# Host-side re-tiling of the projection, FFN and expert weights into partition-major DRAM blocks, with matching loads in the kernel

A Trainium2 kernel in Tile, reviewed for correctness before it was run.

## The reference

~~~python
import jax, jax.numpy as jnp
from jax import lax
import numpy as np
D_MODEL = 1024
BATCH = 1
SEQ = 256
DEPTH = 2
CHUNK = 128
EPS = 1e-6
A_GROUPS = 4
A_GROUP_DIM = 128
A_WIDTH = A_GROUPS * A_GROUP_DIM
B_HEADS = 4
B_KEY_DIM = 64
B_VAL_DIM = 128
B_QK_WIDTH = B_HEADS * B_KEY_DIM
B_V_WIDTH = B_HEADS * B_VAL_DIM
B_GATE_RANK = 16
B_GATE_NORMALIZER = 16.0
EVEN_SPLITS = (A_WIDTH, A_WIDTH, B_QK_WIDTH, B_QK_WIDTH, B_GATE_RANK, B_V_WIDTH, B_V_WIDTH)
EVEN_IN = sum(EVEN_SPLITS)
EVEN_MIX_WIDTH = A_WIDTH + B_V_WIDTH
C_HEADS = 16
C_HEAD_DIM = 64
C_WIDTH = C_HEADS * C_HEAD_DIM
ODD_SPLITS = (C_WIDTH, C_WIDTH, C_WIDTH, C_WIDTH, C_HEADS)
ODD_IN = sum(ODD_SPLITS)
D_FF_DENSE = 2816
N_EXPERTS = 8
TOP_K = 2
D_FF_EXPERT = 3584
N_EVEN = (DEPTH + 1) // 2
N_ODD = DEPTH // 2
kernel_name = "hybrid_gmlp_gla_fox_moe_trunk"
def _split(z, sizes):
    idx = np.cumsum(np.array(sizes))[:-1].tolist()
    return jnp.split(z, idx, axis=-1)
def rmsnorm(x, g):
    xf = x.astype(jnp.float32)
    y = xf * lax.rsqrt(jnp.mean(xf * xf, axis=-1, keepdims=True) + EPS)
    return (y * g.astype(jnp.float32)).astype(x.dtype)
def layernorm(x, g, b):
    xf = x.astype(jnp.float32)
    mu = jnp.mean(xf, axis=-1, keepdims=True)
    xc = xf - mu
    y = xc * lax.rsqrt(jnp.mean(xc * xc, axis=-1, keepdims=True) + EPS)
    return (y * g.astype(jnp.float32) + b.astype(jnp.float32)).astype(x.dtype)
def swiglu(h, w1, w3, w2):
    return (jax.nn.silu(h @ w1) * (h @ w3)) @ w2
def chunk_spatial_gating(u, v, w_s, b_s):
    bsz, seq, _ = u.shape
    n = seq // CHUNK
    mask = jnp.tril(jnp.ones((CHUNK, CHUNK), dtype=bool))
    w = jnp.where(mask[None], w_s, jnp.zeros_like(w_s))
    v5 = v.reshape(bsz, n, CHUNK, A_GROUPS, A_GROUP_DIM)
    mixed = jnp.einsum('gts,bnsgd->bntgd', w, v5) + b_s.T[None, None, :, :, None]
    return (u.reshape(bsz, n, CHUNK, A_GROUPS, A_GROUP_DIM) * mixed).reshape(bsz, seq, A_WIDTH)
def gla_chunked(q, k, v, log_a):
    bsz, seq, nh, dk = q.shape
    dv = v.shape[-1]
    n = seq // CHUNK
    def to_chunks(t):
        return jnp.swapaxes(t.reshape(bsz, n, CHUNK, nh, t.shape[-1]), 0, 1)
    g = jnp.cumsum(log_a.astype(jnp.float32).reshape(bsz, n, CHUNK, nh, dk), axis=2)
    g = jnp.swapaxes(g, 0, 1)
    causal = jnp.tril(jnp.ones((CHUNK, CHUNK), dtype=bool))
    def step(state, inp):
        qc, kc, vc, gc = inp
        qf = qc.astype(jnp.float32)
        kf = kc.astype(jnp.float32)
        vf = vc.astype(jnp.float32)
        o_inter = jnp.einsum('bthk,bhkv->bthv', qf * jnp.exp(gc), state)
        diff = gc[:, :, None] - gc[:, None, :]
        diff = jnp.where(causal[None, :, :, None, None], diff, -jnp.inf)
        attn = jnp.einsum('bthk,bshk,btshk->btsh', qf, kf, jnp.exp(diff))
        o_intra = jnp.einsum('btsh,bshv->bthv', attn, vf)
        g_last = gc[:, -1]
        k_dec = kf * jnp.exp(g_last[:, None] - gc)
        new_state = jnp.exp(g_last)[..., None] * state + jnp.einsum('bshk,bshv->bhkv', k_dec, vf)
        return new_state, o_inter + o_intra
    state0 = jnp.zeros((bsz, nh, dk, dv), jnp.float32)
    _, out = lax.scan(step, state0, (to_chunks(q), to_chunks(k), to_chunks(v), g))
    return jnp.swapaxes(out, 0, 1).reshape(bsz, seq, nh, dv).astype(v.dtype)
def forgetting_attention(q, k, v, log_f):
    bsz, seq, nh, hd = q.shape
    n = seq // CHUNK
    scale = hd ** -0.5
    c = jnp.cumsum(log_f, axis=1)
    c_key = jnp.swapaxes(c, 1, 2)
    q_blocks = jnp.swapaxes(q.reshape(bsz, n, CHUNK, nh, hd), 0, 1)
    c_blocks = jnp.swapaxes(c.reshape(bsz, n, CHUNK, nh), 0, 1)
    s_pos = jnp.arange(seq)
    def block(args):
        qb, cb, bi = args
        logits = jnp.einsum('bthd,bshd->bhts', qb, k).astype(jnp.float32) * scale
        logits = logits + jnp.swapaxes(cb, 1, 2)[..., None] - c_key[:, :, None, :]
        t_pos = bi * CHUNK + jnp.arange(CHUNK)
        mask = s_pos[None, :] <= t_pos[:, None]
        logits = jnp.where(mask[None, None], logits, -jnp.inf)
        p = jax.nn.softmax(logits, axis=-1)
        return jnp.einsum('bhts,bshd->bthd', p.astype(v.dtype), v)
    out = lax.map(block, (q_blocks, c_blocks, jnp.arange(n)))
    return jnp.swapaxes(out, 0, 1).reshape(bsz, seq, nh * hd)
def mixer_even(h, w_in, gate_up, gate_bias, w_s, b_s, ln_g, ln_b, head_g, w_o):
    bsz, seq, _ = h.shape
    z = h @ w_in
    u, v, q, k, g_lr, vb, og = _split(z, EVEN_SPLITS)
    u = jax.nn.gelu(u)
    v = layernorm(jax.nn.gelu(v), ln_g, ln_b)
    a_out = chunk_spatial_gating(u, v, w_s, b_s)
    gate_logit = (g_lr @ gate_up + gate_bias).astype(jnp.float32)
    log_a = jax.nn.log_sigmoid(gate_logit) / B_GATE_NORMALIZER
    qh = q.reshape(bsz, seq, B_HEADS, B_KEY_DIM) * (B_KEY_DIM ** -0.5)
    kh = k.reshape(bsz, seq, B_HEADS, B_KEY_DIM)
    vh = vb.reshape(bsz, seq, B_HEADS, B_VAL_DIM)
    o = gla_chunked(qh, kh, vh, log_a.reshape(bsz, seq, B_HEADS, B_KEY_DIM))
    o = rmsnorm(o, head_g) * jax.nn.silu(og.reshape(bsz, seq, B_HEADS, B_VAL_DIM))
    b_out = o.reshape(bsz, seq, B_V_WIDTH)
    return jnp.concatenate([a_out, b_out], axis=-1) @ w_o
def mixer_odd(h, w_in, forget_bias, q_g, k_g, w_o):
    bsz, seq, _ = h.shape
    z = h @ w_in
    q, k, v, og, f = _split(z, ODD_SPLITS)
    q = rmsnorm(q.reshape(bsz, seq, C_HEADS, C_HEAD_DIM), q_g)
    k = rmsnorm(k.reshape(bsz, seq, C_HEADS, C_HEAD_DIM), k_g)
    v = v.reshape(bsz, seq, C_HEADS, C_HEAD_DIM)
    log_f = jax.nn.log_sigmoid(f.astype(jnp.float32) + forget_bias.astype(jnp.float32))
    o = forgetting_attention(q, k, v, log_f)
    o = o * jax.nn.sigmoid(og)
    return o @ w_o
def moe_swiglu(h, router, w1, w3, w2):
    logits = (h @ router).astype(jnp.float32)
    top_vals, top_idx = lax.top_k(logits, TOP_K)
    top_w = jax.nn.softmax(top_vals, axis=-1)
    gates = jnp.sum(jax.nn.one_hot(top_idx, N_EXPERTS, dtype=jnp.float32) * top_w[..., None], axis=-2)
    gates = gates.astype(h.dtype)
    out = jnp.zeros_like(h)
    for e in range(N_EXPERTS):
        out = out + gates[..., e:e + 1] * swiglu(h, w1[e], w3[e], w2[e])
    return out
def setup_inputs(seed: int = 0) -> dict:
    key = jax.random.key(seed)
    ks = iter(jax.random.split(key, 32))
    f32 = jnp.float32
    def nrm(shape, scale):
        return jax.random.normal(next(ks), shape, f32) * scale
    def gain(shape):
        return 1.0 + 0.05 * jax.random.normal(next(ks), shape, f32)
    d = D_MODEL
    return {
        "x": jax.random.normal(next(ks), (BATCH, SEQ, d), f32),
        "even_norm_mix": gain((N_EVEN, d)),
        "even_w_in": nrm((N_EVEN, d, EVEN_IN), d ** -0.5),
        "even_gate_up": nrm((N_EVEN, B_GATE_RANK, B_QK_WIDTH), B_GATE_RANK ** -0.5),
        "even_gate_bias": nrm((N_EVEN, B_QK_WIDTH), 0.1),
        "even_w_s": nrm((N_EVEN, A_GROUPS, CHUNK, CHUNK), CHUNK ** -0.5),
        "even_b_s": 1.0 + 0.1 * jax.random.normal(next(ks), (N_EVEN, A_GROUPS, CHUNK), f32),
        "even_ln_g": gain((N_EVEN, A_WIDTH)),
        "even_ln_b": nrm((N_EVEN, A_WIDTH), 0.02),
        "even_head_g": gain((N_EVEN, B_HEADS, B_VAL_DIM)),
        "even_w_o": nrm((N_EVEN, EVEN_MIX_WIDTH, d), EVEN_MIX_WIDTH ** -0.5),
        "even_norm_ffn": gain((N_EVEN, d)),
        "even_ffn_w1": nrm((N_EVEN, d, D_FF_DENSE), d ** -0.5),
        "even_ffn_w3": nrm((N_EVEN, d, D_FF_DENSE), d ** -0.5),
        "even_ffn_w2": nrm((N_EVEN, D_FF_DENSE, d), D_FF_DENSE ** -0.5),
        "odd_norm_mix": gain((N_ODD, d)),
        "odd_w_in": nrm((N_ODD, d, ODD_IN), d ** -0.5),
        "odd_forget_bias": 2.0 + 0.5 * jax.random.normal(next(ks), (N_ODD, C_HEADS), f32),
        "odd_q_g": gain((N_ODD, C_HEAD_DIM)),
        "odd_k_g": gain((N_ODD, C_HEAD_DIM)),
        "odd_w_o": nrm((N_ODD, C_WIDTH, d), C_WIDTH ** -0.5),
        "odd_norm_ffn": gain((N_ODD, d)),
        "odd_router": nrm((N_ODD, d, N_EXPERTS), d ** -0.5),
        "odd_exp_w1": nrm((N_ODD, N_EXPERTS, d, D_FF_EXPERT), d ** -0.5),
        "odd_exp_w3": nrm((N_ODD, N_EXPERTS, d, D_FF_EXPERT), d ** -0.5),
        "odd_exp_w2": nrm((N_ODD, N_EXPERTS, D_FF_EXPERT, d), D_FF_EXPERT ** -0.5),
        "final_norm": gain((d,)),
    }
def reference(x, even_norm_mix, even_w_in, even_gate_up, even_gate_bias, even_w_s, even_b_s,
              even_ln_g, even_ln_b, even_head_g, even_w_o, even_norm_ffn, even_ffn_w1,
              even_ffn_w3, even_ffn_w2, odd_norm_mix, odd_w_in, odd_forget_bias, odd_q_g,
              odd_k_g, odd_w_o, odd_norm_ffn, odd_router, odd_exp_w1, odd_exp_w3,
              odd_exp_w2, final_norm):
    for i in range(DEPTH):
        j = i // 2
        if i % 2 == 0:
            h = rmsnorm(x, even_norm_mix[j])
            x = x + mixer_even(h, even_w_in[j], even_gate_up[j], even_gate_bias[j], even_w_s[j],
                               even_b_s[j], even_ln_g[j], even_ln_b[j], even_head_g[j], even_w_o[j])
            h = rmsnorm(x, even_norm_ffn[j])
            x = x + swiglu(h, even_ffn_w1[j], even_ffn_w3[j], even_ffn_w2[j])
        else:
            h = rmsnorm(x, odd_norm_mix[j])
            x = x + mixer_odd(h, odd_w_in[j], odd_forget_bias[j], odd_q_g[j], odd_k_g[j], odd_w_o[j])
            h = rmsnorm(x, odd_norm_ffn[j])
            x = x + moe_swiglu(h, odd_router[j], odd_exp_w1[j], odd_exp_w3[j], odd_exp_w2[j])
    return rmsnorm(x, final_norm)
_drawn_inputs = setup_inputs
def setup_inputs(seed=0):
    import zlib
    import numpy as np
    out = dict(_drawn_inputs(seed))
    spreads = {}
    factors = {'even_ln_b': 3.491, 'odd_q_g': 4.599, 'odd_k_g': 4.676}
    for name, (base, spread) in spreads.items():
        noise = np.random.default_rng([zlib.crc32(name.encode()), seed]).standard_normal(out[name].shape)
        drawn = base * np.exp(spread * noise) if base else spread * noise
        out[name] = __import__('jax').numpy.asarray(drawn.astype(out[name].dtype))
    for name, factor in factors.items():
        out[name] = (out[name] * factor).astype(out[name].dtype)
    return out
~~~

## The kernel before

This version passed the check below.

Parts that the change does not touch are left out, as marked.

~~~python
import numpy as np
from contextlib import ExitStack
import concourse.bass as bass
import concourse.tile as tile
from concourse import mybir
from concourse.bass import ds
F32 = mybir.dt.float32
F32R = mybir.dt.float32r
BF16 = mybir.dt.bfloat16
U32 = mybir.dt.uint32
I32 = mybir.dt.int32
AF = mybir.ActivationFunctionType
OP = mybir.AluOpType
AX = mybir.AxisListType
D = 1024
EPS = 1e-6
RAW_A, RAW_B, SPB = 5, 9, 4
SP_EVEN, SP_FFN = 1, 1
ND = 4
LATE = (12, 3)
AT = 7
FL = 9
RAW_ORDER = (7, 0, 2, 1, 3, 6, 4, 5, 8)
LEVELS = (64, 32, 16, 8, 4, 2, 1)
C_TRI, C_STRICT, C_ONES, C_IOTA, C_EI, C_N = 0, 128, 256, 384, 512, 520
E_U, E_LM, E_N = 0, 1152, 1152 + 448
def shape_constants():
    c = np.zeros((128, C_N), np.float32)
    v = np.zeros((128, E_N), np.float32)
    p = np.arange(128)[:, None]
    t = np.arange(128)[None, :]
    c[:, C_TRI:C_TRI + 128] = p <= t
    c[:, C_STRICT:C_STRICT + 128] = p < t
    c[:, C_ONES:C_ONES + 128] = 1.0
    u = np.zeros((9, 128, 128), np.float32)
    for i, m in enumerate(LEVELS):
        b = (t // (2 * m)) * 2 * m + m - 1
        u[i if i < 4 else i + 1] = np.where(t > b, (p > b) & (p <= t), (p > t) & (p <= b))
        s = p
        r = np.arange(64)[None, :]
        tt = (r // m) * 2 * m + m + r % m
        v[:, E_LM + 64 * i:E_LM + 64 * i + 64] = (s // (2 * m) == tt // (2 * m)) & (s % (2 * m) < m)
    u[4] = p > t
    u[8] = p <= t
    v[:, E_U:E_U + 1152] = np.transpose(u, (1, 0, 2)).reshape(128, 1152) / 16.0
    c[:, C_IOTA:C_IOTA + 128] = t + 1
    c[:, C_EI:C_EI + 8] = np.arange(8)[None]
    return c, v
def body(tc, A, out):
    nc = tc.nc
    V, S, T, G = nc.vector, nc.scalar, nc.tensor, nc.gpsimd
    ctx = ExitStack()
    with ctx:
        perm = ctx.enter_context(tc.tile_pool(name="perm", bufs=1))
        rawp = ctx.enter_context(tc.tile_pool(name="rawp", bufs=RAW_A))
        sp = ctx.enter_context(tc.tile_pool(name="sp", bufs=SPB))
        sm = ctx.enter_context(tc.tile_pool(name="sm", bufs=2))
        psum = ctx.enter_context(tc.tile_pool(name="psum", bufs=1, space=bass.MemoryType.PSUM))
        def P_mm():
            return psum.tile([128, 512], F32, name="mm", tag="mm", bufs=4)
        def P_tr():
            return psum.tile([128, 512], F32, name="tr", tag="tr", bufs=2)
        def P_y():
            return psum.tile([128, 512], F32, name="y", tag="y", bufs=2)
        big = ctx.enter_context(tc.tile_pool(name="big", bufs=1))
        x = perm.tile([128, 2, D], F32, name="x")
        xsrc = A["x"].rearrange("o (a p) d -> p (o a) d", p=128)
        ident = perm.tile([128, 128], F32, name="ident")
# ... lines 69 to 71 left out
        nhalf = perm.tile([128, 16], F32, name="nhalf")
        G.memset(nhalf, -0.5)
        cst = perm.tile([128, C_N], F32, name="cst")
        rr = perm.tile([128, 8, 8], F32, name="rr")
        small = perm.tile([128, 3], F32, name="small")
# ... lines 77 to 79 left out
        ones = cst[:, C_ONES:C_ONES + 128]
        def bcast(ap, n):
            return bass.AP(tensor=ap.tensor, offset=ap.offset, ap=[[0, 128], [1, n]])
        def gain(ap, eng=None):
            g = sm.tile([128, D], F32, name="gain", tag="gain", bufs=1)
            (eng or nc.gpsimd).dma_start(g, bcast(ap, D))
            return g
        gains = []
        class Slot:
            def __init__(self, pool, tag):
                self.pool, self.tag = pool, tag
            def tile(self, shape, dtype, name, tag):
                return self.pool.tile(shape, dtype, name=name, tag=self.tag)
        raws = [rawp] * RAW_A
        count, once = [0], {}
        def raw_tile(k, n):
# ... lines 96 to 99 left out
            r = src.tile([128, 2048], F32, name="raw", tag="raw")
            return r[:, :k * n].rearrange("p (k n) -> p k n", k=k)
        def load(ap, fine=False):
            k, n = ap.shape[1], ap.shape[2]
            step = min(k, 2048 // n)
            res = []
            for k0 in range(0, k, step):
                r = raw_tile(step, n)
                m = 1 if fine else step
                for j in range(0, step, m):
                    nc.sync.dma_start(r[:, j:j + m], ap[:, k0 + j:k0 + j + m])
                res.append(r)
            return res
        def whole():
            return tuple(sp.tile([128, 1024], F32R, name=n, tag=n) for n in ("wh", "wl"))
        def extra(pool, tag):
            def pair():
                t = pool.tile([128, 2, 1024], F32R, name="w", tag=tag)
# ... lines 118 to 126 left out
        def split(rs):
            res = []
            for r in rs:
                k, n = r.shape[1], r.shape[2]
                step = min(k, 1024 // n)
                for k0 in range(0, k, step):
# ... lines 133 to 141 left out
        def q(op, /, *a, **k):
            with ExitStack() as st:
                for i in queue.values():
                    st.enter_context(tc.issue_after(i))
                r = op(*a, **k)
            queue[r.ins.engine] = r.ins
            return r
        def mm3(ps, a, w, start, stop):
            T.matmul(ps, a[0], w[0], start=start, stop=False)
            T.matmul(ps, a[0], w[1], start=False, stop=False)
            T.matmul(ps, a[1], w[0], start=False, stop=stop)
        def wcols(ap, c0, n):
            return ap[:, c0:c0 + n].rearrange("(k p) n -> p k n", p=128)
        def rstd_of(ss, n, scale):
            m = sm.tile([128, 16], F32, name="m", tag="ms")
            V.tensor_scalar(m[:, :n], ss, scale, EPS, op0=OP.mult, op1=OP.add)
            r = sm.tile([128, 16], F32, name="r", tag="rstd")
            G.tensor_tensor(r[:, :n], m[:, :n], nhalf[:, :n], op=OP.pow)
            return r
        def rstd_log(ss, n, scale):
            m = sm.tile([128, 16], F32, name="m", tag="ms")[:, :n]
            V.tensor_scalar(m, ss, scale, EPS, op0=OP.mult, op1=OP.add)
            r = sm.tile([128, 16], F32, name="r", tag="rstd")
            y = r[:, :n]
            S.activation(y, m, AF.Ln)
            S.activation(y, y, AF.Exp, scale=-0.5)
            t = sm.tile([128, 16], F32, name="t", tag="rt")[:, :n]
# ... lines 169 to 181 left out
        def rms(tt, g, after=None, h=None):
            if h is None:
                h = sm.tile([128, D], F32, name="h", tag="h")
            ss = sm.tile([128, 1], F32, name="ss", tag="ss")
# ... lines 186 to 195 left out
        def first_norm(mx, src, wsrc):
            g1 = mx.tile([1, D], F32, name="g1")
            one = mx.tile([1, 128], F32, name="one")
# ... lines 199 to 203 left out
            hT = tuple(perm.tile([128, 8, 256], F32R, name=n, tag=n) for n in ("hTh", "hTl"))
            h = [sm.tile([128, D], F32, name="h", tag="h") for _ in range(2)]
            ss = sm.tile([128, 2], F32, name="ss", tag="ss2")
# ... lines 207 to 265 left out
        def norm_T(g):
            hh = perm.tile([128, 8, 256], F32R, name="hTh", tag="hTh")
            hl = perm.tile([128, 8, 256], F32R, name="hTl", tag="hTl")
# ... lines 269 to 280 left out
        def proj_g(aT, src, sink, n=512, tt_outer=False):
            w = split(load(src))
            K = len(w)
# ... lines 284 to 327 left out
        def logsig(pool, dst, z, n, bias=0.0):
            p = z.shape[0]
            a = pool.tile([p, n], F32, name="lsa") if hasattr(pool, "tile") else pool[:, 0]
            S.activation(a, z, AF.Abs, bias=bias)
# ... lines 332 to 335 left out
            else:
                b = pool[:, 1]
                V.tensor_scalar(b, z, bias, 0.0, op0=OP.add, op1=OP.min)
                V.tensor_sub(dst, b, a)
        def add_x(tt, c0, n, ps):
            V.tensor_add(x[:, tt, c0:c0 + n], x[:, tt, c0:c0 + n], ps)
        def out_proj(mixT, src, norm):
            for c in range(2):
                g = proj_g(mixT, wcols(src, c * 512, 512),
                           lambda tt, ps, c=c: add_x(tt, c * 512, 512, ps), tt_outer=True)
                for i, _ in enumerate(g):
                    if c == 1 and i == AT:
                        next(norm)
            return next(norm, None)
        last_silu = None
        def gated(ps1, ps3, n, pool=None):
            nonlocal last_silu
            s1 = (pool or sm).tile([128, 512], F32, name="s1", tag="s1", bufs=2)[:, :n]
            last_silu = S.activation(s1, ps1, AF.Silu)
            V.tensor_mul(s1, ps3, s1)
            return s1
        def dense_ffn(aT, fp, norm):
            w1, w3, w2 = (A[f"even_ffn_w{i}"][0] for i in (1, 3, 2))
            F = w1.shape[1]
            fs = [(0, F % 512)] * (F % 512 > 0) + [(f0, 512) for f0 in range(F % 512, F, 512)]
            def turn(s1, n):
                res = []
                for tt in range(2):
                    fh = fp.tile([128, 4, 128], F32R, name="fh", tag="fh", bufs=2)
                    fl = fp.tile([128, 4, 128], F32R, name="fl", tag="fl", bufs=2)
                    to_T(s1[tt], n // 128, fh, fl, 0)
                    res.append((fh, fl))
                return res
            def down(f0, n, fT, norm=None):
                w = split(load(w2[f0:f0 + n].rearrange("(k p) n -> p k n", p=128)))
                K = n // 128
                for tt in range(2):
                    y = [P_y(), P_y()]
                    for k in range(K):
                        for c in range(2):
                            mm3(y[c], (fT[tt][0][:, k], fT[tt][1][:, k]),
                                tuple(q[:, c * 512:(c + 1) * 512] for q in w[k]), k == 0, k == K - 1)
                    for c in range(2):
                        add_x(tt, c * 512, 512, y[c])
                    if norm is not None:
                        hT = next(norm)
                return hT if norm is not None else None
            prev = None
            for i, (f0, n) in enumerate(fs):
                p1, p3 = {}, {}
                g1 = proj_g(aT, wcols(w1, f0, n), p1.__setitem__, n, tt_outer=i == 0)
                g3 = proj_g(aT, wcols(w3, f0, n), p3.__setitem__, n, tt_outer=i == 0)
                for _ in range(9 if i else 8):
                    next(g1)
                if i == 0:
                    for _ in range(8):
                        next(g3)
                if prev is not None:
                    fT = turn(prev[0], prev[2])
                drain(g1)
                if prev is not None:
                    down(prev[1], prev[2], fT)
                drain(g3)
                prev = ([gated(p1[tt], p3[tt], n, fp) for tt in range(2)], f0, n)
            return down(prev[1], prev[2], turn(prev[0], prev[2]), norm)
        def even_mixer(mx):
            win = A["even_w_in"][0]
            glT = mx.tile([32, 256], F32, name="glT")
            V.memset(glT, 1.0)
            hT, pg = first_norm(mx, A["even_norm_mix"], wcols(win, 1536, 128))
            V.tensor_copy(glT[0:16], pg[0:16])
            rq = load(wcols(win, 1024, 512))
            gu = mx.tile([17, 256], F32, name="gu")
            nc.sync.dma_start(gu[0:16], A["even_gate_up"][0])
            nc.sync.dma_start(gu[16:17], A["even_gate_bias"])
            cse = mx.tile([128, E_N], F32, name="cse", tag="cse")
            nc.sync.dma_start(cse, A["cse"])
            lng = mx.tile([128, 512], F32, name="lng")
            nc.sync.dma_start(lng, bcast(A["even_ln_g"], 512))
            lnb = mx.tile([128, 512], F32, name="lnb")
            nc.sync.dma_start(lnb, bcast(A["even_ln_b"], 512))
            ws = mx.tile([128, 4, 128], F32, name="ws")
            bs = mx.tile([128, 4, 128], F32, name="bs")
            hg = mx.tile([128, 512], F32, name="hg")
            qT = mx.tile([128, 2, 256], F32, name="qT")
            kT = mx.tile([128, 2, 256], F32, name="kT")
# ... lines 422 to 429 left out
            lah = mx.tile([128, 2, 256], F32R, name="lah")
            lal = mx.tile([128, 2, 256], F32R, name="lal")
# ... lines 432 to 435 left out
            la = mx.tile([128, 512], F32, name="la")
# ... lines 437 to 439 left out
            um = mx.tile([128, 9, 128], F32R, name="um", tag="um")
            S.activation(um, cse[:, E_U:E_U + 1152].rearrange("p (u t) -> p u t", u=9), AF.Copy)
            lmask = mx.tile([128, 7, 64], I32, name="lmask")
# ... lines 443 to 451 left out
            vb = mx.tile([128, 2, 512], F32, name="vb")
            aT = mx.tile([128, 2, 2, 2, 128], F32, name="aT")
            st = mx.tile([128, 2, 256], F32, name="state")
            sog = mx.tile([128, 2, 512], F32, name="sog")
            vn = mx.tile([128, 2, 512], F32, name="vn")
            po, ro = {}, {}
            def linear_attention():
                E0 = big.tile([128, 4, 2, 2, 128], F32, name="E0", tag="b0")
                E1 = big.tile([128, 3, 2, 2, 128], F32, name="E1", tag="b1")
                KD = mx.tile([128, 2, 128], F32, name="KD")
                CU = mx.tile([128, 2, 128], F32, name="CU")
# ... lines 463 to 498 left out
                kd = mx.tile([128, 256], F32, name="kd")
                V.tensor_copy(kd, pt[:, :256])
                yield 1
                for i, m in enumerate(LEVELS):
                    W = mx.tile([128, 2, 2, 128], F32, name="W", tag="W", bufs=2)
                    def lv(ap):
                        return ap.rearrange("p a (n w m) -> p (a n) w m", w=2, m=m)
                    Wv = lv(W.rearrange("p a c t -> p a (c t)"))
                    Ev = lv((E0[:, i] if i < 4 else E1[:, i - 4]).rearrange("p a c t -> p a (c t)"))
# ... lines 508 to 532 left out
                for p in range(2):
                    for par in range(2):
                        sl = slice(par * 64, (par + 1) * 64)
                        V.tensor_copy(st[sl, p, par * 128:(par + 1) * 128],
                                      pst[sl, p * 256 + par * 128:p * 256 + (par + 1) * 128])
                while (1, "mix") not in ro:
                    yield 1
                for c in range(2):
# ... lines 541 to 550 left out
                    sq = sm.tile([128, 512], F32, name="sqo", tag="h")
                    S.activation(sq, po[c], AF.Square)
                    ss = sm.tile([128, 4], F32, name="sso", tag="sso")
# ... lines 554 to 556 left out
            def sink_v(tt, ps):
                gv = sm.tile([128, 512], F32, name="gv", tag="s1", bufs=2)
                S.activation(gv, ps, AF.Gelu_apprx_tanh)
                sta = sm.tile([128, 6], F32, name="sta", tag="st")
                V.bn_stats(sta, gv)
                mv = sm.tile([128, 2], F32, name="mv", tag="mv")
# ... lines 563 to 570 left out
            uT = mx.tile([128, 4, 256], F32, name="uT", tag="cse")
            mix = {}
            def spatial():
                mix["h"] = big.tile([128, 8, 256], F32R, name="mTh", tag="b0")
                mix["l"] = big.tile([128, 8, 256], F32R, name="mTl", tag="b1")
                for c in range(2):
# ... lines 577 to 580 left out
                    a = sm.tile([128, 4, 128], F32, name="a", tag="s1", bufs=2)
                    V.tensor_add(a, pm.rearrange("p (g t) -> p g t", g=4), bs)
                    V.tensor_mul(a, a, uT[:, :, c * 128:(c + 1) * 128])
                    dh, dl = (mix[q][:, 0:4, c * 128:(c + 1) * 128] for q in "hl")
                    S.activation(dh, a, AF.Copy)
                    V.tensor_sub(dl, a, dh.bitcast(F32))
                    ro[c, "mix"] = True
            def sink_og(tt, ps):
                S.activation(sog[:, tt], ps, AF.Silu)
                V.tensor_mul(sog[:, tt], sog[:, tt], hg)
            def mains():
                yield proj_g(hT, wcols(win, 512, 512), sink_v)
                G.affine_select(ws, ws, pattern=[[0, 4], [1, 128]], base=0, channel_multiplier=-1,
                                compare_op=OP.is_ge, fill=0.0)
                yield proj_g(hT, wcols(win, 1552, 512), sink_vb)
                yield proj_T_g(hT, load(wcols(win, 0, 512)),
                               lambda j, ps: S.activation(uT[:, j], ps, AF.Gelu_apprx_tanh))
                og = proj_g(hT, wcols(win, 2064, 512), sink_og, tt_outer=True)
                for i in range(2):
                    next(og)
                spatial()
                yield og
            weave(mains(), linear_attention())
            for c in range(2):
                ob = sm.tile([128, 512], F32, name="ob", tag="s1", bufs=2)
                for h in range(4):
                    V.scalar_tensor_tensor(ob[:, h * 128:(h + 1) * 128], po[c][:, h * 128:(h + 1) * 128],
                                           ro[c][:, h:h + 1], sog[:, c, h * 128:(h + 1) * 128],
                                           op0=OP.mult, op1=OP.mult)
                to_T(ob, 4, mix["h"][:, :, c * 128:(c + 1) * 128], mix["l"][:, :, c * 128:(c + 1) * 128], 4)
            return lambda norm: out_proj((mix["h"], mix["l"]), A["even_w_o"][0], norm)
        def odd_mixer(hT, mx, slots, dram):
            win = A["odd_w_in"][0]
            fr = raw_tile(8, 128)
            V.memset(fr, 0.0)
            nc.gpsimd.dma_start(fr[:, :, 0:16], wcols(win, 4096, 16))
            gk = mx.tile([128, 1], F32, name="gk")
            V.tensor_scalar(gk, small[:, 0:1], small[:, 1:2], 0.125, op0=OP.mult, op1=OP.mult)
            gains.append(gain(A["odd_norm_ffn"]))
            qT = big.tile([128, 8, 256], F32, name="fqT", tag="b0")
            kT = big.tile([128, 8, 256], F32, name="fkT", tag="b1")
            scaled = []
            def sink_qk(dst, scale, c):
                def f(tt, ps):
                    sq = sm.tile([128, 512], F32, name="sqh", tag="h")
                    S.activation(sq, ps, AF.Square)
                    ss = sm.tile([128, 8], F32, name="ssh", tag="sso")
                    V.tensor_reduce(ss, sq.rearrange("p (h d) -> p h d", h=8), axis=AX.X, op=OP.add)
                    r = rstd_log(ss, 8, 1.0 / 64)
                    n = sm.tile([128, 512], F32, name="qn", tag="s1", bufs=2)
# ... lines 631 to 644 left out
                return f
            proj(hT, wcols(win, 0, 512), sink_qk(qT, None, 0), tt_outer=True)
            tmp = slots[7].tile([128, 2048], F32, name="tmp", tag="raw")
            lsp = tmp[0:16, 0:1024].rearrange("p (a t) -> p a t", a=4)
            lfT, cT = lsp[:, 0], lsp[:, 1]
            lf, cn = (tmp[:, 1024 + 32 * i:1056 + 32 * i].rearrange("p (a h) -> p a h", a=2) for i in range(2))
            proj_T(hT, [fr], lambda j, ps: logsig(lsp[:, 2:4], lfT, ps[0:16], 256, small[0:16, 2:3]), nb=1)
            pt = P_tr()
            for tt in range(2):
# ... lines 654 to 666 left out
            cd = dram.tile([16, 256], F32, name="cd")
            nc.gpsimd.dma_start(cd, cT)
            CB1 = [slots[i].tile([128, 8, 256], F32, name="CB1", tag="raw") for i in range(2)]
            CB0 = slots[2].tile([128, 2, 8, 128], F32, name="CB0", tag="raw")
            for i in range(2):
                nc.gpsimd.dma_start(CB1[i], cd[None, i * 8:i * 8 + 8, :].to_broadcast([128, 8, 256]))
            def bias(i):
                hs = slice(i * 8, i * 8 + 8)
                V.tensor_sub(CB0[:, i], cn[:, 0, hs, None].to_broadcast([128, 8, 128]), CB1[i][:, :, 0:128])
                V.tensor_sub(CB1[i], cn[:, 1, hs, None].to_broadcast([128, 8, 256]), CB1[i])
                for cb in (CB0[:, i], CB1[i][:, :, 128:256]):
                    G.affine_select(cb, cb, pattern=[[0, 8], [-1, 128]], base=0, channel_multiplier=1,
                                    compare_op=OP.is_ge, fill=-3.0e38)
            proj(hT, wcols(win, 1024, 512), sink_qk(kT, gk[:, 0:1], 0))
            with tc.issue_after(scaled[-1]):
                bias(0)
            v = slots[3].tile([128, 2, D], F32, name="v", tag="raw")
            def sink_vv(c):
                return lambda tt, ps: S.activation(v[:, tt, c * 512:(c + 1) * 512], ps, AF.Copy)
            proj(hT, wcols(win, 2048, 512), sink_vv(0))
            rs = mx.tile([128, 2, 16], F32, name="rs", tag="sel")
            oall = slots[4].tile([128, 2, D], F32, name="oall", tag="raw")
            lp = slots[6].tile([128, 4, 512], F32, name="lp", tag="raw")
            turns = [0, 0]
            def scores(tt, hs):
# ... lines 692 to 700 left out
                mx_ = sm.tile([128, 4], F32, name="mx", tag="mx")
# ... lines 702 to 705 left out
                nm = sm.tile([128, 4], F32, name="nm", tag="nm")
# ... lines 707 to 726 left out
            def attention(tt, hb, h0):
# ... lines 728 to 744 left out
                if h0 + 2 * nh == hb * 8 + 8:
                    ri = sm.tile([128, 8], F32, name="ri", tag="ri")
                    V.reciprocal(ri, rs[:, tt, hb * 8:hb * 8 + 8])
                    V.tensor_mul(oall[:, tt, hb * 512:(hb + 1) * 512].rearrange("p (h d) -> p h d", h=8),
                                 po.rearrange("p (h d) -> p h d", h=8),
                                 ri[:, :, None].to_broadcast([128, 8, 64]))
            weave([proj_g(hT, wcols(win, 512, 512), sink_qk(qT, None, 1))], attention(0, 0, 0))
            weave([proj_g(hT, wcols(win, 1536, 512), sink_qk(kT, gk[:, 0:1], 1))], attention(1, 0, 0))
            bias(1)
            weave([proj_g(hT, wcols(win, 2560, 512), sink_vv(1))], attention(1, 0, 4))
            og = slots[5].tile([128, 2, D], F32, name="og", tag="raw")
            def sink_og(c):
                return lambda tt, ps: V.tensor_copy(og[:, tt, c * 512:(c + 1) * 512], ps)
            def finish(tt):
                S.activation(og[:, tt], og[:, tt], AF.Sigmoid)
                for c in range(2):
                    o = og[:, tt, c * 512:(c + 1) * 512]
                    V.tensor_mul(o, oall[:, tt, c * 512:(c + 1) * 512], o)
                    to_T(o, 4, mh[:, :, tt * 128:(tt + 1) * 128], ml[:, :, tt * 128:(tt + 1) * 128], 4 * c)
            weave([proj_g(hT, wcols(win, 3072, 512), sink_og(0))], attention(0, 1, 8))
            last = proj_g(hT, wcols(win, 3584, 512), sink_og(1), tt_outer=True)
            def head():
                for _ in range(8):
                    next(last)
                    yield
            weave([head()], attention(1, 1, 8))
            weave([last], attention(1, 1, 12))
            mh = big.tile([128, 8, 256], F32R, name="fmh", tag="b0")
            ml = big.tile([128, 8, 256], F32R, name="fml", tag="b1")
            for tt in range(2):
                finish(tt)
            return lambda: out_proj((mh, ml), A["odd_w_o"][0], iter([None, None]))
        def moe(mp):
            ew1, ew3, ew2 = (A[f"odd_exp_w{i}"][0] for i in (1, 3, 2))
            FC = ew1.shape[2] // 512
            def w_of(e, f):
                return (wcols(ew1[e], f * 512, 512), wcols(ew3[e], f * 512, 512),
                        ew2[e, f * 512:(f + 1) * 512].rearrange("(k p) n -> p k n", p=128))
            cb = cst[:, C_TRI:C_TRI + 128].bitcast(BF16)
            V.tensor_copy(cb, cst[:, C_STRICT:C_STRICT + 256])
            rw = sm.tile([128, 8, 16], F32R, name="rw", tag="s1", bufs=2)
            S.activation(rw[:, :, 0:8], rr, AF.Copy)
            V.tensor_sub(rw[:, :, 8:16], rr, rw[:, :, 0:8].bitcast(F32))
            hn = [sm.tile([128, D], F32, name="hn", tag="h") for _ in range(2)]
            iota_e = cst[:, C_EI:C_EI + 8]
            lg = mp.tile([128, 2, 8], F32, name="lgt")
            v8 = mp.tile([128, 2, 8], F32, name="v8")
            i8 = mp.tile([128, 2, 8], U32, name="i8")
            f8 = mp.tile([128, 2, 2], F32, name="f8")
            oh = mp.tile([128, 2, 8], F32, name="oh")
            mask = mp.tile([128, 2, 8], F32, name="mask")
            maskb = mp.tile([128, 2, 8], BF16, name="maskb")
            pos = mp.tile([128, 2, 8], F32, name="pos")
# ... lines 798 to 801 left out
            hT = (perm.tile([128, 8, 256], F32R, name="hTh", tag="hTh"),
                  perm.tile([128, 8, 256], F32R, name="hTl", tag="hTl"))
            ss = mp.tile([128, 2, 2], F32, name="ss2")
            rs = mp.tile([128, 2], F32, name="rs2")
            pt, pl = {}, {}
            w1 = []
            def half(c):
                return slice(c * 512, (c + 1) * 512)
# ... lines 810 to 833 left out
            def hi_w(i):
                wh = sp.tile([128, 1024], F32R, name="wh", tag="wh").rearrange("p (k n) -> p k n", k=2)
                wl = sp.tile([128, 1024], F32R, name="wl", tag="wl").rearrange("p (k n) -> p k n", k=2)
                q(S.activation, wh, l1[i // 2][:, (i % 2) * 2:(i % 2) * 2 + 2], AF.Copy)
                w1.append((wh, wl))
            def lo_w(i):
                for j in range(2):
                    q(V.tensor_sub, w1[i][1][:, j], l1[i // 2][:, (i % 2) * 2 + j], w1[i][0][:, j].bitcast(F32))
            def route(tt, c):
                if c == 0:
# ... lines 844 to 875 left out
            def dense(tt, i):
                if i == 0:
                    pl["d", tt] = P_mm()
                for k in range(ND):
                    a, w = tsl(hT, k, tt), [v[:, k % 2] for v in w1[k // 2]]
                    q(T.matmul, pl["d", tt], a[i == 1], w[i == 2], start=i + k == 0,
                      stop=i == 2 and k == ND - 1)
# ... lines 883 to 891 left out
            ex = mp.tile([128, 2], F32, name="ex")
# ... lines 893 to 895 left out
            sel0 = mp.tile([128, 2, 128], F32R, name="sel", tag="sel")
# ... lines 897 to 912 left out
            fs = big.tile([128, 2, 512], F32, name="fs", tag="b0")
# ... lines 914 to 921 left out
            xb = (perm.tile([128, 8, 256], F32R, name="xbh", tag="hTh"),
                  perm.tile([128, 8, 256], F32R, name="xbl", tag="hTl"))
# ... lines 924 to 927 left out
            def gates():
                w1 = mp.tile([128, 2], F32, name="w1")
                q(V.tensor_scalar, w1, ex, 1.0, None, op0=OP.add)
                q(V.reciprocal, w1, w1)
                q(V.tensor_mul, ex, ex, w1)
                gt = mp.tile([128, 2, 8], F32, name="gt")
                q(V.tensor_sub, gt, mask, oh)
                q(V.tensor_mul, gt, gt, ex[:, :, None].to_broadcast([128, 2, 8]))
                for tt in range(2):
                    q(V.scalar_tensor_tensor, gt[:, tt], oh[:, tt], w1[:, tt:tt + 1], gt[:, tt],
                      op0=OP.mult, op1=OP.add)
                q(S.activation, gs[:, :, :, 0], gt, AF.Copy)
# ... lines 940 to 943 left out
                cmax = mp.tile([128, 1], F32, name="cmax")
                q(V.tensor_reduce, cmax, pc, axis=AX.X, op=OP.max)
                q(V.tensor_copy, cint, cmax)
            gs = mp.tile([128, 2, 8, 2], F32R, name="gs")
            cint = mp.tile([128, 1], I32, name="cint")
            hp, xps = [], []
            def part(tt):
                if tt:
                    hi = sm.tile([128, D], F32R, name="hi", tag="h")
                    lo = mp.tile([128, D], F32R, name="lo")
                else:
                    t = mp.tile([128, 2, D], F32R, name="hl", tag="hl")
# ... lines 956 to 961 left out
            def gather(posms, iota, par):
                n = len(posms)
                sel = mp.tile([128, 2, 256], F32R, name="sel", tag="sel")
# ... lines 965 to 970 left out
                if n == 2 and not xps:
                    xps.append(sm.tile([128, 8, 128], F32, name="xp", tag="h"))
# ... lines 973 to 996 left out
            def back(sel, gate, res):
# ... lines 998 to 1003 left out
                sT = mp.tile([128, 256], F32R, name="sT", tag="sT", bufs=2)
                q(S.activation, sT, pb[:, 0:256], AF.Copy)
                gv = mp.tile([128, 1], F32, name="gv1", tag="gv1", bufs=2)
# ... lines 1007 to 1009 left out
            def scatter(y, sT, gv):
                yb = big.tile([128, 2, D], F32R, name="yb", tag="b0")
# ... lines 1012 to 1025 left out
            def experts(es, w_of, posm, gate, iota, first=False):
                steps = [(e, f) for e in es for f in range(FC)]
                n = len(steps)
                seq = []
# ... lines 1030 to 1036 left out
                def ahead():
                    while state["split"] < min(len(seq), state["mm"] + (
# ... lines 1039 to 1043 left out
                        src = raw[kind, st][j // 2]
                        m = src.shape[1] // 2
                        src = src[:, (j % 2) * m:(j % 2 + 1) * m]
                        wh = sp.tile([128, 1024], F32R, name="wh", tag="wh").rearrange("p (k n) -> p k n", k=m)
                        wl = sp.tile([128, 1024], F32R, name="wl", tag="wl").rearrange("p (k n) -> p k n", k=m)
# ... lines 1049 to 1051 left out
                def quarter(kind, st, j, ps, a, start, stop):
                    wh, wl = wq.pop((kind, st, j))
                    if kind == "B":
                        prods = [(c, j, w[:, 0, half(c)], i) for w, i in ((wh, 0), (wl, 0), (wh, 1))
                                 for c in range(2)]
                        if stop:
                            prods.sort(key=lambda t: t[0])
                    else:
                        prods = ([(0, 2 * j + m, wh[:, m], i) for m in range(2) for i in range(2)] +
# ... lines 1061 to 1066 left out
                if first:
                    for j in range(4):
                        wq["A", 0, j] = w1[j]
                    raw["C", 0] = l3
                    state["split"] = 4
# ... lines 1072 to 1075 left out
                else:
                    nxt = [r for r in gather([posm(es[0])], iota, 0)][-1]
                    ahead()
                prev, side, pick, y = None, iter(()), None, None
                for i in range(n + 1):
                    def downs(st, fT):
# ... lines 1082 to 1085 left out
                        for j in range(4):
                            quarter("B", st, j, y, fT, f == 0 and j == 0, f == FC - 1 and j == 3)
                            yield j
                            ahead()
                        if f == FC - 1 and st < n - 1:
                            side = scatter(y, *prev[1][0])
                    if i == n:
# ... lines 1093 to 1098 left out
                    for j in range(4):
                        if first and i == 0 and j < ND // 2:
                            if j:
                                ahead()
                                continue
                            for tt in range(2):
                                q(T.matmul, p1, sel0[:, tt].bitcast(F32), fs[:, tt], start=tt == 0,
                                  stop=False)
                            state["mm"] += ND // 2
                            continue
                        quarter("A", i, j, [p1], cur, j == 0, j == 3)
                        if j == 2 and prev is not None:
                            fT = turn(prev[0])
                        ahead()
                        if f == 2 and j == 0 and cur[3] is not None:
                            other = second(cur[2], cur[3], (i // FC + 1) % 2)
                        if f in (2, 3) and j == 0 and cur[3] is not None:
                            nxt = next(other)
                    s1 = sm.tile([128, 512], F32, name="s1", tag="s1", bufs=2)
# ... lines 1118 to 1121 left out
                    for j in range(4):
# ... lines 1123 to 1128 left out
                        if j < 2:
# ... lines 1130 to 1132 left out
                            if f == 3:
                                if j == 0:
                                    rear = back(cur[2][0], gate(e), bk)
                                next(rear)
                        if e != es[-1] and i // FC % 2 == 0:
                            if f == FC - 3 and j == 0:
                                nx = es[es.index(e) + 1:][:2]
                                pick = gather([posm(v) for v in nx], iota, 1)
# ... lines 1141 to 1147 left out
                    if i == n - 1:
                        for j in downs(i - 1, fT):
                            if j == 1:
                                fT = turn(s1, [b[:, 0:4] for b in side_of((i // FC + 1) % 2)])
                if first:
                    close(y, *prev[1][0])
                else:
                    drain(scatter(y, *prev[1][0]))
            def turn(s1, dst=None):
                if dst is None:
                    t = sm.tile([128, 2, 4, 128], F32R, name="fT", tag="gain", bufs=1)
# ... lines 1159 to 1166 left out
            def close(y, sT, gv):
# ... lines 1168 to 1170 left out
                yb = big.tile([128, 2, D], F32R, name="yb", tag="b0")
# ... lines 1172 to 1190 left out
                put(0, 0); put(0, 1); rstd(1); put(1, 0); put(1, 1)
            experts(list(range(8)), w_of, lambda e: pos[:, :, e:e + 1], lambda e: gs[:, :, e], iota, True)
            over = nc.values_load(cint[0:1, 0:1], min_val=0, max_val=256)
            with tc.If(over > 128):
                iota2 = cst[:, C_ONES:C_ONES + 128]
                V.tensor_scalar(iota2, iota, 128.0, None, op0=OP.add)
                with tc.For_i(0, 8, 1) as ei:
                    queue.clear()
                    pe = mp.tile([128, 2, 1], F32, name="pe")
                    V.tensor_scalar(pe, pos[:, :, ds(ei, 1)], 1.0, None, op0=OP.mult)
                    ge = mp.tile([128, 2, 2], F32R, name="ge")
                    V.tensor_scalar(ge, gs[:, :, ds(ei, 1)].rearrange("p a e n -> p a (e n)").bitcast(F32),
                                    1.0, None, op0=OP.mult)
                    def w_dyn(e, f):
                        a1, a3 = (w[ds(ei, 1), :, f * 512:(f + 1) * 512].rearrange(
                            "e (k p) n -> p (e k) n", p=128) for w in (ew1, ew3))
                        return a1, a3, ew2[ds(ei, 1), f * 512:(f + 1) * 512].rearrange(
                            "e (k p) n -> p (e k) n", p=128)
                    experts([0], w_dyn, lambda e: pe, lambda e: ge, iota2)
                final()
        osrc = out.rearrange("o (a p) d -> p (o a) d", p=128)
        def final():
            g = raw_tile(1, D)[:, 0]
            nc.sync.dma_start(g, bcast(A["final_norm"], D))
            hf = raw_tile(2, D)
            after = None
            for tt in range(2):
                for c, h, after in rms(tt, g, after, hf[:, tt]):
                    cs = slice(c * 512, (c + 1) * 512)
                    nc.sync.dma_start(osrc[:, tt, cs], h[:, cs])
        with tc.tile_pool(name="mx", bufs=1) as mx:
            phase(*[extra(mx, f"w{i}") for i in range(SP_EVEN)])
            out_even = even_mixer(mx)
        with tc.tile_pool(name="fp", bufs=1) as fp:
# ... lines 1225 to 1228 left out
        with tc.tile_pool(name="mp", bufs=1) as mp, tc.tile_pool(name="rawq", bufs=1) as rawq, \
                tc.tile_pool(name="dram", bufs=1, space=bass.MemoryType.DRAM) as dram:
# ... lines 1231 to 1239 left out
            once[5] = Slot(mp, "hl")
            moe(mp)
def kernel(**inputs):
    import concourse.bacc as _bacc
    from concourse.bass_utils import run_bass_kernel_spmd as _run
    nc = _bacc.Bacc("TRN2", target_bir_lowering=False, num_devices=1,
                     dynamic_dma_scratch_size=2048)
    arrays, aps = {}, {}
    for n, a in inputs.items():
        if n == "even_w_s":
            n, a = "w_s_T", np.transpose(a[0], (0, 2, 1))
        arrays[n] = np.ascontiguousarray(a)
    small = np.zeros((128, 3), np.float32)
    small[:, 0] = np.tile(inputs["odd_q_g"][0], 2)
    small[:, 1] = np.tile(inputs["odd_k_g"][0], 2)
    small[0:16, 2] = inputs["odd_forget_bias"][0]
    arrays["small"] = small
    arrays["cst"], arrays["cse"] = shape_constants()
    for n, a in arrays.items():
        aps[n] = nc.dram_tensor(n, a.shape, F32, kind="ExternalInput").ap()
    for n in ("even_b_s", "even_head_g"):
        aps[n] = aps[n].rearrange("o a b -> o (a b)")
    aps["final_norm"] = aps["final_norm"].rearrange("(o d) -> o d", o=1)
    o = nc.dram_tensor("out", (1, 256, 1024), F32, kind="ExternalOutput").ap()
    with tile.TileContext(nc) as tc:
        body(tc, aps, o)
    r = _run(nc, [arrays], core_ids=[0])
    return r.results[0]["out"]
~~~

## The change

The weights that are read in column blocks are cut and reordered on the host, so that each block is stored as 128 partition rows, each holding its k-tiles side by side. `wcols` then names a ready-made DRAM tensor, and the expert weights become `(expert, block, partition, row)` arrays. Each load of these weights can then read one long contiguous run per partition instead of many short rows. The on-chip tiles, their shapes and all arithmetic stay as they were.

~~~diff
--- before.py
+++ after.py
@@ -23,8 +23,19 @@
 RAW_ORDER = (7, 0, 2, 1, 3, 6, 4, 5, 8)
 LEVELS = (64, 32, 16, 8, 4, 2, 1)
 C_TRI, C_STRICT, C_ONES, C_IOTA, C_EI, C_N = 0, 128, 256, 384, 512, 520
 E_U, E_LM, E_N = 0, 1152, 1152 + 448
+CHUNKS = {
+    "even_w_in": ((1536, 128), (1024, 512), (512, 512), (1552, 512), (0, 512), (2064, 512)),
+    "even_w_o": ((0, 512), (512, 512)),
+    "even_ffn_w1": ((0, 256),) + tuple((c, 512) for c in range(256, 2816, 512)),
+    "even_ffn_w3": ((0, 256),) + tuple((c, 512) for c in range(256, 2816, 512)),
+    "odd_w_in": tuple((c, 512) for c in range(0, 4096, 512)),
+    "odd_w_o": ((0, 512), (512, 512)),
+}
+def tiled(a):
+    k, n = a.shape[0] // 128, a.shape[1]
+    return a.reshape(k, 128, n).transpose(1, 0, 2).reshape(128, k * n)
 def shape_constants():
     c = np.zeros((128, C_N), np.float32)
     v = np.zeros((128, E_N), np.float32)
     p = np.arange(128)[:, None]
@@ -149,10 +160,10 @@
         def mm3(ps, a, w, start, stop):
             T.matmul(ps, a[0], w[0], start=start, stop=False)
             T.matmul(ps, a[0], w[1], start=False, stop=False)
             T.matmul(ps, a[1], w[0], start=False, stop=stop)
-        def wcols(ap, c0, n):
-            return ap[:, c0:c0 + n].rearrange("(k p) n -> p k n", p=128)
+        def wcols(name, c0, n):
+            return A[f"{name}_{c0}"].rearrange("p (k n) -> p k n", n=n)
         def rstd_of(ss, n, scale):
             m = sm.tile([128, 16], F32, name="m", tag="ms")
             V.tensor_scalar(m[:, :n], ss, scale, EPS, op0=OP.mult, op1=OP.add)
             r = sm.tile([128, 16], F32, name="r", tag="rstd")
@@ -354,10 +365,10 @@
             last_silu = S.activation(s1, ps1, AF.Silu)
             V.tensor_mul(s1, ps3, s1)
             return s1
         def dense_ffn(aT, fp, norm):
-            w1, w3, w2 = (A[f"even_ffn_w{i}"][0] for i in (1, 3, 2))
-            F = w1.shape[1]
+            w1, w3, w2 = "even_ffn_w1", "even_ffn_w3", A["even_ffn_w2"][0]
+            F = w2.shape[0]
             fs = [(0, F % 512)] * (F % 512 > 0) + [(f0, 512) for f0 in range(F % 512, F, 512)]
             def turn(s1, n):
                 res = []
                 for tt in range(2):
@@ -398,9 +409,9 @@
                 drain(g3)
                 prev = ([gated(p1[tt], p3[tt], n, fp) for tt in range(2)], f0, n)
             return down(prev[1], prev[2], turn(prev[0], prev[2]), norm)
         def even_mixer(mx):
-            win = A["even_w_in"][0]
+            win = "even_w_in"
             glT = mx.tile([32, 256], F32, name="glT")
             V.memset(glT, 1.0)
             hT, pg = first_norm(mx, A["even_norm_mix"], wcols(win, 1536, 128))
             V.tensor_copy(glT[0:16], pg[0:16])
@@ -607,14 +618,14 @@
                     V.scalar_tensor_tensor(ob[:, h * 128:(h + 1) * 128], po[c][:, h * 128:(h + 1) * 128],
                                            ro[c][:, h:h + 1], sog[:, c, h * 128:(h + 1) * 128],
                                            op0=OP.mult, op1=OP.mult)
                 to_T(ob, 4, mix["h"][:, :, c * 128:(c + 1) * 128], mix["l"][:, :, c * 128:(c + 1) * 128], 4)
-            return lambda norm: out_proj((mix["h"], mix["l"]), A["even_w_o"][0], norm)
+            return lambda norm: out_proj((mix["h"], mix["l"]), "even_w_o", norm)
         def odd_mixer(hT, mx, slots, dram):
-            win = A["odd_w_in"][0]
+            win = "odd_w_in"
             fr = raw_tile(8, 128)
             V.memset(fr, 0.0)
-            nc.gpsimd.dma_start(fr[:, :, 0:16], wcols(win, 4096, 16))
+            nc.gpsimd.dma_start(fr[:, :, 0:16], A["odd_w_f"].rearrange("p (k n) -> p k n", n=16))
             gk = mx.tile([128, 1], F32, name="gk")
             V.tensor_scalar(gk, small[:, 0:1], small[:, 1:2], 0.125, op0=OP.mult, op1=OP.mult)
             gains.append(gain(A["odd_norm_ffn"]))
             qT = big.tile([128, 8, 256], F32, name="fqT", tag="b0")
@@ -772,15 +783,15 @@
             mh = big.tile([128, 8, 256], F32R, name="fmh", tag="b0")
             ml = big.tile([128, 8, 256], F32R, name="fml", tag="b1")
             for tt in range(2):
                 finish(tt)
-            return lambda: out_proj((mh, ml), A["odd_w_o"][0], iter([None, None]))
+            return lambda: out_proj((mh, ml), "odd_w_o", iter([None, None]))
         def moe(mp):
-            ew1, ew3, ew2 = (A[f"odd_exp_w{i}"][0] for i in (1, 3, 2))
-            FC = ew1.shape[2] // 512
+            ew1, ew3, ew2 = (A[f"odd_exp_w{i}"] for i in (1, 3, 2))
+            FC = ew1.shape[1]
             def w_of(e, f):
-                return (wcols(ew1[e], f * 512, 512), wcols(ew3[e], f * 512, 512),
-                        ew2[e, f * 512:(f + 1) * 512].rearrange("(k p) n -> p k n", p=128))
+                return tuple(w[e, f].rearrange("p (k n) -> p k n", k=k)
+                             for w, k in ((ew1, 8), (ew3, 8), (ew2, 4)))
             cb = cst[:, C_TRI:C_TRI + 128].bitcast(BF16)
             V.tensor_copy(cb, cst[:, C_STRICT:C_STRICT + 256])
             rw = sm.tile([128, 8, 16], F32R, name="rw", tag="s1", bufs=2)
             S.activation(rw[:, :, 0:8], rr, AF.Copy)
@@ -1201,12 +1212,10 @@
                     ge = mp.tile([128, 2, 2], F32R, name="ge")
                     V.tensor_scalar(ge, gs[:, :, ds(ei, 1)].rearrange("p a e n -> p a (e n)").bitcast(F32),
                                     1.0, None, op0=OP.mult)
                     def w_dyn(e, f):
-                        a1, a3 = (w[ds(ei, 1), :, f * 512:(f + 1) * 512].rearrange(
-                            "e (k p) n -> p (e k) n", p=128) for w in (ew1, ew3))
-                        return a1, a3, ew2[ds(ei, 1), f * 512:(f + 1) * 512].rearrange(
-                            "e (k p) n -> p (e k) n", p=128)
+                        return tuple(w[ds(ei, 1), f].rearrange("e p (k n) -> p (e k) n", k=k)
+                                     for w, k in ((ew1, 8), (ew3, 8), (ew2, 4)))
                     experts([0], w_dyn, lambda e: pe, lambda e: ge, iota2)
                 final()
         osrc = out.rearrange("o (a p) d -> p (o a) d", p=128)
         def final():
@@ -1247,8 +1256,18 @@
     arrays, aps = {}, {}
     for n, a in inputs.items():
         if n == "even_w_s":
             n, a = "w_s_T", np.transpose(a[0], (0, 2, 1))
+        if n in CHUNKS:
+            for c0, w in CHUNKS[n]:
+                arrays[f"{n}_{c0}"] = np.ascontiguousarray(tiled(a[0][:, c0:c0 + w]))
+            if n == "odd_w_in":
+                arrays["odd_w_f"] = np.ascontiguousarray(tiled(a[0][:, 4096:4112]))
+            continue
+        if n in ("odd_exp_w1", "odd_exp_w3"):
+            a = a[0].reshape(8, 8, 128, 7, 512).transpose(0, 3, 2, 1, 4).reshape(8, 7, 128, 4096)
+        if n == "odd_exp_w2":
+            a = a[0].reshape(8, 7, 4, 128, 1024).transpose(0, 1, 3, 2, 4).reshape(8, 7, 128, 4096)
         arrays[n] = np.ascontiguousarray(a)
     small = np.zeros((128, 3), np.float32)
     small[:, 0] = np.tile(inputs["odd_q_g"][0], 2)
     small[:, 1] = np.tile(inputs["odd_k_g"][0], 2)
~~~

## The check

The check is the build for the chip, then a run in the instruction-level simulator with its race detector on. The run must end, and the outputs must be finite and agree with the reference within bounds. The ways it can end:

A. it passes
B. a data race: two accesses to the same memory (SBUF, PSUM or DRAM) that nothing orders, a PSUM bank conflict among them
C. a semaphore race: a wait that different increments can meet, or an increment or clear that is not ordered with a wait and can change what the wait sees
D. deadlock or hang: instructions wait on each other for ever, whether the build finds the cycle, the simulator stops, or the run times out
E. NaN or inf turns up in an output or on the way
F. wrong values: finite, but they differ from the reference by more than the check allows
G. a read of memory that was never written or still holds another tile's data, or an access out of bounds
H. the build refuses the kernel: no space, an operand or instruction that the hardware rules do not allow, or a check of the builder such as low-precision accumulation
I. the chip stops the program with an error

## The review, before the run

The change touches only DRAM layout, the source access patterns of loads, and host packing. No SBUF or PSUM tile, pool depth, engine or matmul order is edited in the diff.

**Names and coverage.** `wcols(name, c0, n)` reads `A[f"{name}_{c0}"]`, so every call needs a `CHUNKS` entry of the same start and width.
- `even_w_in` is called with 1536/128, 1024, 512, 1552, 0 and 2064, all listed. The last block ends at 2064+512 = 2576 = EVEN_IN.
- In the dense FFN, 2816 % 512 = 256, so `fs` is (0,256) and then 256, 768, 1280, 1792, 2304. `CHUNKS` has the same six starts. `F = w2.shape[0]` is 2816 because `even_ffn_w2` is still packed as before.
- `odd_w_in` is called at the eight multiples of 512 up to 3584, all listed. The forget columns 4096:4112 travel as `odd_w_f`.
- `out_proj` receives a string and asks for 0 and 512, both present.

A leftover `win[...]` or `A["odd_w_in"]` in unseen lines would stop tracing, but every visible use was converted.

**Layout of the 2-D weights.** `tiled` makes `(k,128,n)`, transposes to `(128,k,n)` and flattens. The kernel undoes this with `"p (k n) -> p k n", n=n`. Element [p,k,c] is row k*128+p, exactly what `"(k p) n -> p k n"` gave. For `odd_w_f` the row is 8*16 = 128 elements and `n=16` gives k = 8, matching `fr[:, :, 0:16]`. The memset of `fr` still covers the other columns.

**Layout of the experts.** `w1`/`w3`: (8,8,128,7,512) is (e,k,p,f,n), transposed (0,3,2,1,4) to (e,f,p,k,n). The row is 8*512 = 4096. `w2`: (8,7,4,128,1024) is (e,f,k,p,n), transposed (0,1,3,2,4). The row is 4*1024 = 4096. `w_of` splits with k = 8, 8, 4 and `FC = ew1.shape[1]` = 7. Shapes handed to `load` remain [128,8,512] and [128,4,1024].

**Dynamic path.** `w[ds(ei, 1), f]` has shape [1,128,4096], and `"e p (k n) -> p (e k) n"` merges e with k although their strides do not chain. This path is built even when `over > 128` is false, so it is the least trusted place. The old `ew2` slice is a precedent: its e stride was 3584*1024, while k covered only 4*128*1024, and it merged because e has size one. The remaining novelty is an integer index after a `ds`, which only adds a constant offset. The loop runs 0..7 over a first dimension of 8, so it stays in bounds.

**DMA.** `load` still computes `step = min(k, 2048 // n)`, so it makes the same transfers into the same raw tiles. A partition's source run grows from 2 KiB to 8 KiB for a four-tile group of 512 columns. Per the Trainium skill, "DMA: Bandwidth & Descriptors", a descriptor moves one contiguous run, so counts fall. The `odd_w_f` load keeps 64-byte runs on the SBUF side, so the GpSimd queue has no more descriptors than before.

**Ordering and slots.** The new tensors are external inputs that nothing writes, so there is no DRAM race. Raw tiles are filled by the same `nc.sync.dma_start` calls, and Tile derives the waits. Shorter modelled loads can shift the schedule, but tiles of one tag are still first written in code order. `q` still chains the MoE work by engine.

**Host and numerics.** `continue` skips the original array only after its blocks are stored. `a[0]` drops the leading dimension of one. Everything stays float32 and the matmul products and their order are unchanged, so routing sees the same logits.

**PSUM.** Groups, `start`/`stop` flags and banks are unchanged.

Chances: A 91%, B 1%, C 1%, D 1%, E 0.5%, F 1.5%, G 1%, H 2.5%, I 0.5%.

Forecast: A

## The result

The version passed the check. It also gave the right result on a Trainium2 chip.

## Why

The change holds because the host packing and the kernel's access patterns are exact inverses, and everything after the load receives the same tile as before.

**Two-dimensional weights.** `a.reshape(k, 128, n).transpose(1, 0, 2).reshape(128, k * n)` puts row k*128+p of the weight at partition row p, position k. `A[f"{name}_{c0}"].rearrange("p (k n) -> p k n", n=n)` reads it back as [p, k, n]. The old `"(k p) n -> p k n"` with `p=128` named the same element. Without the transpose, the flat size would be unchanged and the build would have nothing to refuse. The values would be finite and wrong.

**Block names.** Each `wcols` call now needs a stored block of the same start and width. The FFN starts follow from `F = w2.shape[0]` = 2816: first (0, 256), then 512-wide blocks at 256, 768, 1280, 1792 and 2304, as in `CHUNKS`. A missing start would fail at the dictionary lookup while the kernel is traced. A stored width that differs from the requested one is worse if it still divides: the rearrange would yield another k.

The even input blocks overlap on purpose. Block 1536 is 128 wide, and `pg[0:16]` takes the gate rows from it. Block 1552 holds columns 1552 to 2063 in full. Each is its own array, so the overlap is only a duplicate.

**Forget columns.** `tiled(a[0][:, 4096:4112])` has rows of 8*16 = 128 elements, and `n=16` gives the eight k-tiles that `fr[:, :, 0:16]` expects.

**Experts.** For `w1` and `w3`, the axes (e, k, p, f, n) go through `transpose(0, 3, 2, 1, 4)` to (e, f, p, k, n). For `w2`, (e, f, k, p, n) goes through `transpose(0, 1, 3, 2, 4)` to (e, f, p, k, n). Both end in rows of 4096, so swapped axes would also pass the reshape and give finite wrong values. The kernel's k of 8, 8 and 4 matches the packing. `FC = ew1.shape[1]` is 7, which is the former 3584 // 512.

**Dynamic path.** `w[ds(ei, 1), f].rearrange("e p (k n) -> p (e k) n", k=k)` merges an axis of size one with k. The expert stride is 7*128*4096 elements and k covers 4096, so the strides do not chain. The merge is sound because e has one entry. The former `ew2` slice did the same: its expert stride was 3584*1024, while its k covered 4*128*1024.

**Ordering.** The new arrays are `ExternalInput` tensors, and no line shown writes them. `load` computes the same step and fills the same raw tiles, so the waits that Tile derives join the same writers and readers.

**What the evidence does not settle.** The passing result shows that the dynamic path builds. It does not show that `over > 128` was true, so the values loaded by `w_dyn` may be untested. No run with a part left out is shown. No timing is shown either, so a gain in speed is not established. The left-out lines cannot be checked by reading here; the pass and the chip result are what vouch for them.

## On a chip

A simulator pass leaves open how the longer source runs behave in the chip's DMA engines, in completion order and in speed; the correct result on the chip answers the values for that run, and no timing is shown. The Trainium skill's "DMA: Bandwidth & Descriptors" says that data descriptors carry no barrier and that only the full semaphore count of 16 means the data has landed, so correctness rests on the waits that Tile derives for each load.

## The review in hindsight

The forecast was right. The deciding step was to write each packing as an axis order and compare it with the kernel's pattern, as in "(8,8,128,7,512) is (e,k,p,f,n), transposed (0,3,2,1,4) to (e,f,p,k,n)", together with checking every `CHUNKS` start against its calls.

The review also closed its least trusted place by code. The non-chaining merge had a precedent in the old `ew2` slice, and the axis has size one.

One real gap remains. The review says that the dynamic path "is built even when `over > 128` is false", but it does not go on to say that a pass may therefore leave the path's loaded values untested. Its argument for that path rests on reading alone. It also speaks of "Shorter modelled loads" without anything shown about how the model times them.

## What to carry to other kernels

When weights are re-tiled on the host, write the packed axis order beside the kernel's pattern and compare a general element, because transposes of equal size raise no shape error. Check that every start and width requested has a stored block, including ragged first blocks and overlapping ones. When an axis is merged with another of unrelated stride, check that its size is one. Ask whether a conditional path was executed or only built before counting a pass as evidence for its values.
